# A change to a kernel

A Trainium2 kernel in raw Bass. Each change is traced through the code before it is run; then its result is given, and at the end why.

## The inputs

From the reference program:

~~~python
D_MODEL = 1024
BATCH = 1
SEQ = 512
DEPTH = 1
GRID_W = 64
N_MEM = 256
HEAD_DIM = 64
NA_HEADS = 6
NA_WIDTH = NA_HEADS * HEAD_DIM
NA_WIN_ROWS = 8
NA_WIN_COLS = 16
RW_HEADS = 6
RW_WIDTH = RW_HEADS * HEAD_DIM
DECAY_LORA = 64
AAA_LORA = 64
GATE_LORA = 128
MEM_HEADS = 4
MEM_WIDTH = MEM_HEADS * HEAD_DIM
N_BRANCH = 3
N_EXPERTS = 16
EC_CAPACITY = 2
EXPERT_FF = 2 * D_MODEL
RMS_EPS = 1e-6
GN_EPS = 64e-5
IN_WIDTHS = (NA_WIDTH, NA_WIDTH, NA_WIDTH, RW_WIDTH, RW_WIDTH, RW_WIDTH, DECAY_LORA, AAA_LORA, GATE_LORA, MEM_WIDTH, D_MODEL, D_MODEL, D_MODEL)
D_IN = sum(IN_WIDTHS)
CHUNK = 64
MIX_A_WIDTH = D_MODEL // 2
MIX_B_WIDTH = D_MODEL - MIX_A_WIDTH
A_GROUPS = 8
A_GROUP_DIM = MIX_A_WIDTH // A_GROUPS
A_BLOCK = 128
B_HEADS = 8
B_HEAD_DIM = MIX_B_WIDTH // B_HEADS
B_LEFT_CHUNKS = 8
B_BAND = (B_LEFT_CHUNKS + 1) * CHUNK
REL_CLIP = 128
PEER_HEADS = 8
PEER_NKEYS = 128
PEER_EXPERTS = PEER_NKEYS * PEER_NKEYS
PEER_QDIM = 256
PEER_HALF = PEER_QDIM // 2
EPS = 1e-6
def setup_inputs(seed=0):
    out = dict(first_inputs(seed))
    for name, value in second_inputs(seed + 1).items():
        if name != "x":
            out[name + "_2"] = value
    return out
def setup_inputs(seed=0):
    import zlib
    import numpy as np
    out = dict(_drawn_inputs(seed))
    spreads = {}
    factors = {'norm_mix_g': 3.11,
     'norm_mem_g': 8.0,
     'na_rpb': 5.493,
     'rw_mu_w': 7.635,
     'rw_w2': 2.843,
     'rw_a0': 3.193,
     'rw_k_k': 27.675,
     'rw_k_a': 4.714,
     'rw_ln_g': 23.326,
     'rw_ln_b': 18.137,
     'norm_ffn_g': 3.375,
     'ln_mix_g_2': 3.97,
     'gmlp_norm_g_2': 20.282,
     'q_norm_g_2': 8.0,
     'k_norm_g_2': 8.0,
     'rel_bias_2': 24.149,
     'ln_ffn_g_2': 64.0,
     'gmlp_b_s_2': 3.545}
    for name, (base, spread) in spreads.items():
        noise = np.random.default_rng([zlib.crc32(name.encode()), seed]).standard_normal(out[name].shape)
        drawn = base * np.exp(spread * noise) if base else spread * noise
        out[name] = jnp.asarray(drawn.astype(out[name].dtype))
    for name, factor in factors.items():
        out[name] = (out[name] * factor).astype(out[name].dtype)
    return out
~~~

## The kernel

This version passes the check below. Parts that the changes do not touch are left out, as marked.

~~~python
import itertools
import math
import numpy as np
import concourse.bass as bass
from concourse import mybir
F32, F32R, I32, U32 = mybir.dt.float32, mybir.dt.float32r, mybir.dt.int32, mybir.dt.uint32
ACT, ALU, AX = mybir.ActivationFunctionType, mybir.AluOpType, mybir.AxisListType
ADD, SUB, MUL, MAX = ALU.add, ALU.subtract, ALU.mult, ALU.max
C_IDENT, C_ONES, C_M4, C_LVL, C_EYE, C_HEADS, C_SPREAD, C_SCAN, C_BD, C_IOTA, C_WM, C_EM, C_ES, C_END = (
    0, 128, 256, 512, 896, 960, 992, 1280, 1792, 1920, 2432, 2560, 2688, 2696)
(K_MIX, K_MEM, K_FFN, K_MIX2, K_FFN2, K_MU, K_MUWA, K_W0, K_A0, K_KK, K_KA, K_RK, K_LNG, K_LNB, K_QN, K_KN, K_END) = (
    0, 8, 16, 24, 32, 40, 58, 60, 66, 72, 75, 78, 81, 84, 87, 88, 89)
# ... lines 13 to 15 left out
NS = 3
# ... lines 17 to 19 left out
class Counts:
    def __init__(self):
        self.point, self.total, self.strict = {}, {}, False
    def set(self, name, sem, n):
        if not self.strict:
            assert self.point.get(name, (sem,))[0] is sem, name
            self.point[name] = (sem, n)
class Engine:
    def __init__(self, e, counts, sem):
        self.e, self.c, self.sems, self.seen = e, counts, sem, {}
        self.sem, self.n, self.link = None, 0, None
    def signals(self, name):
        self.sem, self.n = self.sems[name], 0
    def wait_ge(self, *names):
        for name in names:
            if name in self.c.point:
                self.at_least(*self.c.point[name])
            else:
                assert not self.c.strict, name
    def at_least(self, sem, n):
        if self.seen.get(id(sem), 0) < n:
            self.e.wait_ge(sem, n)
            self.seen[id(sem)] = n
    def own(self):
        if self.n:
            self.at_least(self.sem, self.n if self.link is None else self.link)
    def done(self, inst, name=None):
        inst.then_inc(self.sem, 1)
        self.n += 1
        if name is not None:
            self.mark(name)
    def mark(self, name):
        self.c.set(name, self.sem, self.n)
    def dma(self, out, in_, sem, name):
        s = self.sems[sem]
# ... lines 55 to 64 stand in the diff
        i = self.e.matmul(out, l, r, start=st, stop=sp, skip_group_check=True)
        if name is not None:
            self.done(i, name)
    def tr(self, out, in_, ident, name=None):
        i = self.e.transpose(out, in_, ident[0:in_.shape[0], 0:in_.shape[0]])
        if name is not None:
            self.done(i, name)
    def split(self, out, pairs, name, st=True, sp=True):
        for k, (l, r) in enumerate(pairs):
            end = k == len(pairs) - 1
            self.mm(out, l[0], r[0], st and k == 0, False)
            self.mm(out, l[0], r[1], False, False)
            self.mm(out, l[1], r[0], False, sp and end, name if end else None)
class Lanes(Engine):
# ... lines 79 to 81 left out
    def ts(self, o, a, s1, op, s2=None, op2=None, name=None, free=False):
        free or self.own()
        if op2 is None:
            self.done(self.e.tensor_scalar(o, a, s1, None, op), name)
        else:
            self.done(self.e.tensor_scalar(o, a, s1, s2, op, op2), name)
    def stt(self, o, a, sc, b, o0, o1, name=None, free=False):
        free or self.own()
        self.done(self.e.scalar_tensor_tensor(out=o, in0=a, scalar=sc, in1=b, op0=o0, op1=o1), name)
    def cp(self, o, a, name=None, free=False):
        free or self.own()
        self.done(self.e.tensor_copy(o, a), name)
# ... lines 94 to 102 left out
    def ttr(self, o, a, b, scale, start, o0, o1, acc, name=None, free=False):
        free or self.own()
        self.done(self.e.tensor_tensor_reduce(out=o, in0=a, in1=b, scale=scale, scalar=start, op0=o0, op1=o1, accum_out=acc), name)
# ... lines 106 to 118 left out
    def act(self, o, a, f, name=None, **k):
        self.own()
        self.done(self.e.activation(o, a, f, **k), name)
class Turn:
    def __init__(self, name, ids, first=()):
        self.name, self.ids, self.n, self.first = name, ids, 0, first
    def next(self, tag="", skip=0):
        self.n += skip
        n, k = self.n, len(self.ids)
        self.n += 1
        before = [(self.name, n - k)] if n >= k else list(self.first)
        return self.ids[n % k], (self.name, n), before
def bc(ap, n):
    return ap.to_broadcast(list(ap.shape[:-1]) + [n])
def pair(ap):
    return ap.rearrange("p (a b) -> p a b", a=2)
def block_program(nc, I, O):
    def T(name, off, *shape, dt=F32):
        n = int(np.prod(shape))
        assert off + n <= WORDS, (name, off, shape)
# ... lines 139 to 142 left out
        return a.rearrange("p (" + " ".join(names) + ") -> p " + " ".join(names), **dict(zip(names, shape)))
    def A(name, off, *shape, dt=F32):
        assert D0 + off + int(np.prod(shape)) <= O_TAIL, (name, off, shape)
# ... lines 146 to 148 left out
    PS = [nc.alloc_psum_tensor(f"ps{i}", [128, 512], F32)[:, :] for i in range(8)]
# ... lines 150 to 152 left out
    ident, ones = cons[:, 0:128], cons[:, C_ONES:C_ONES + 128]
# ... lines 154 to 163 left out
    def sp_tile(sp, t, after):
        sp.wait_ge(*after)
        sp.dma(ring[t % NS], I["wt"][t], f"ring{t % NS}", ("tile", t))
# ... lines 167 to 170 left out
    pr, pk, pv = (A(n, 1542 * i, 3, 514) for i, n in enumerate(("p_r", "p_k", "p_v")))
# ... lines 172 to 175 left out
    T1, T3, T4, T5, T2 = (A(n, T1o + 1536 * i, 3, 512) for i, n in enumerate(("rw_t1", "rw_t3", "rw_t4", "rw_t5", "rw_t2")))
# ... lines 177 to 182 left out
    Tm, TT, X1 = (A(n, T1o + 1536 + 384 * i, 6, 64) for i, n in enumerate(("inv_t", "inv_tt", "inv_x")))
# ... lines 184 to 211 left out
        dv.tt(lo, w, hi.bitcast(F32), SUB, name=("wlo", n))
# ... lines 213 to 215 left out
    def pe_start(pe):
        pe.signals("pe_in")
        for i2 in range(2):
            for c in range(8):
                pe.wait_ge("ident", ("xn_a", 2 * i2), ("xn_a", 2 * i2 + 1))
# ... lines 221 to 294 left out
    def po_start(po):
        po.signals("pool_rw")
        po.fill(small[:, 8:9], 1.0, name="one_a")
        po.wait_ge(("hlo", 7), ("tr_h", 7))
# ... lines 299 to 329 left out
        for _ in range(MEM_LAG):
# ... lines 331 to 337 left out
        for half in range(2):
# ... lines 339 to 367 left out
        for _ in range(MEM_LAG - 2):
# ... lines 369 to 415 left out
        ac.act(sc, sc, ACT.Sqrt, name="mem_std")
        for _ in range(MEM_LAG - 1):
# ... lines 418 to 425 left out
        for half in range(2):
# ... lines 427 to 463 left out
        before = iter(())
# ... lines 465 to 473 left out
        for _ in before:
# ... lines 475 to 488 left out
        b, use, before = turn.next()
# ... lines 490 to 534 left out
        b, use, _ = turn.next()
# ... lines 536 to 541 left out
        ac.act(T5, T5, ACT.Exp, scale=-DECAY, name=("e0", d))
        ac.act(T3, T4, ACT.Exp, scale=DECAY, name=("e1", d))
        ac.act(T4, T4, ACT.Exp, scale=-DECAY, name=("e2", d))
# ... lines 545 to 573 left out
        turn.next(skip=5)
# ... lines 575 to 578 left out
        dv.tt(T5, T4, T3, SUB, name=("e0_in", d))
# ... lines 580 to 586 left out
        dv.tt(K, K, P1, MUL, name=("k_new", d))
# ... lines 588 to 594 left out
        dv.tt(T2, T2, T1, MUL, name=("b_vec", d))
# ... lines 596 to 619 left out
    def po_prep(po, d):
        if d == 0:
            po.wait_ge(("evict_in", 10), ("proj", 10))
        else:
            po.wait_ge(("y_ps", 0, 7), ("state", 0, 7))
        po.fill(SS[0], 0.0, name=("zero_state", d))
# ... lines 626 to 638 left out
    def pe_matrix(pe, turn, d, j):
# ... lines 640 to 682 left out
        for n in range(1, 6):
# ... lines 684 to 691 left out
            for g in range(2):
                b, use, before = turn.next()
                pe.wait_ge(("x", d, j, n, g), ("tt", d, j, n - 1, g), *before)
                for i in range(3):
                    for q in range(2):
                        x, tt = X1[HALF[1 - q], 3 * g + i, :], TT[HALF[1 - q], 3 * g + i, :]
                        last = (i, q) == (2, 1)
# ... lines 699 to 702 left out
        b, use, before = turn.next()
# ... lines 704 to 721 left out
        b, use, before = turn.next()
# ... lines 723 to 758 left out
        b, use, _ = turn.next()
# ... lines 760 to 771 left out
        b, use, _ = turn.next()
# ... lines 773 to 789 left out
        for _ in range(4):
# ... lines 791 to 795 left out
        level(dv, BT[1], slice(0, 6), 1, M4, name=("masked", d, j, 1))
# ... lines 797 to 825 left out
    def pe_chunks(pe, turn, d, j):
        M4, ATok, At, U0 = bufs(j)
        for q in range(2):
# ... lines 829 to 832 left out
            for e in range(2):
                b, use, before = turn.next()
                pe.wait_ge(("at", d, j, q), ("state", d, n - 1) if n else ("zero_state", d), *before)
# ... lines 836 to 909 left out
        for _ in range(6):
# ... lines 911 to 960 left out
    def halve(dv, src, hi, lo, name=None):
        dv.cp(hi, src)
        dv.tt(lo, src, hi.bitcast(F32), SUB, name=name)
# ... lines 964 to 1019 left out
        ps, use, before = out_bank(("var",))
# ... lines 1021 to 1058 left out
        ps, use, _ = out_bank(("var",))
# ... lines 1060 to 1080 left out
        ac.act(N5, lg, ACT.Sigmoid, name="sig_g")
# ... lines 1082 to 1205 left out
    def ac_btile(ac, m, tile, taken, n0=0):
# ... lines 1207 to 1337 left out
    def ac_norm(ac, i, junk, sq, col0=0, of=None):
# ... lines 1339 to 1342 left out
        ac.act(q, q, ACT.Sqrt, name=(sq, "std", i))
# ... lines 1344 to 1373 left out
    GA = [L(f"ga{i}", 4096 * i, 4096) for i in range(4)]
    GW = [T(f"gw{i}", O_RING + 4096 * i, 4096) for i in range(4)]
    slots = GW[0:1] + GA + GW[1:4]
# ... lines 1377 to 1397 left out
        return next(n for n in range(192) if n not in EXTRA and turn_of(n) == r)
# ... lines 1399 to 1416 left out
    def po_moe(po):
        po.signals("pool_moe")
        for i in range(4):
            po.wait_ge(("xn1", i))
            po.dma(h_dram.rearrange("(a p) f -> p a f", p=128)[:, i, :], XN1[:, i, :], f"h_stored{i // 2}", ("h_stored", i))
        for c in range(8):
            if c == 0:
                po.wait_ge("route_end", ("h_stored", 1), ("h_stored", 3))
            if c == 1:
                po.wait_ge(("moe", 3))
            if c >= 2:
                po.wait_ge(("x_ps", c - 2))
            po.gather(XE[c % 2], h_dram, ii8[:, c:c + 1], f"xe{c % 2}", ("xe", c))
    def pe_moe(pe):
# ... lines 1431 to 1434 left out
        for _ in range(5):
# ... lines 1436 to 1440 left out
        for _ in range(3):
# ... lines 1442 to 1453 left out
        for c in range(8):
            for fh in range(2):
# ... lines 1456 to 1469 left out
                for f4 in range(2):
                    b, use, before = xt.next()
                    f0 = 8 * fh + 4 * f4
                    pe.wait_ge(("gated", c, fh), *before)
# ... lines 1474 to 1533 left out
        dv.cp(ii8, ti8, name="route_end")
# ... lines 1535 to 1573 left out
        ac.act(lgt, lgt, ACT.Exp, name="exp_r")
        xt = Turn("moe_x", XBK)
        xt.next()
        b, use, _ = xt.next()
# ... lines 1578 to 1604 left out
    def M(name, off, *shape, dt=F32):
        assert off + int(np.prod(shape)) <= WORDS - D0, (name, off, shape)
        return T(name, D0 + off, *shape, dt=dt)
# ... lines 1608 to 1626 left out
    TILES = 22
    Q0, K0, V0, GV0, GU0, O0, P0 = 0, 2, 4, 6, 8, 10, 14
# ... lines 1629 to 1636 left out
    def sp_tile2(sp, s):
# ... lines 1638 to 1641 left out
        elif s < 15:
            sp.wait_ge(("used", 8))
        elif s < 17:
            sp.wait_ge(("used", 27 - s))
        else:
            sp.wait_ge(("used", s - 2))
        sem = f"early{s - 13}" if s in (13, 14) else f"ring{(s + 1) % NS if s < 13 else s % 2}"
        sp.dma(place2(s), I["wt2"][SEQ[s] if s < 10 else s % TILES], sem, ("tile2", s))
# ... lines 1650 to 1710 left out
        yield from ((key, b) for key, b in ((("out", 6), 7), (("out", 7), 6), (("out", 8), 7), (("o", 0), 6), (("out", 9), 6), (("o", 1), 7),
                                            (("o", 2), 6), (("o", 3), 7), (("sp", 0), 6), (("sp", 1), 7)))
# ... lines 1713 to 1726 left out
    def pe_first(pe, few):
# ... lines 1728 to 1760 left out
        def rows_of_query(i):
            b, use, before = few.next()
            w = w8(place2(P0))
            pe.wait_ge(("tile2", P0), ("f_t", i, 0), ("f_t", i, 1), *before)
# ... lines 1765 to 1830 left out
        for j in range(2):
            ps, use, before = FIRST["gu", j]
            pe.wait_ge(("gu", 0), before)
# ... lines 1834 to 1856 left out
        b, use, before = few.next()
        w = w8(place2(P0 + 1))
        pe.wait_ge(("tile2", P0 + 1), ("f_t", 1, 0), ("f_t", 1, 1), *before)
# ... lines 1860 to 1866 left out
    def ac_first(ac, few):
        ac.signals("act_mix2")
        sc = st8[:, 8:10]
        def out(s):
# ... lines 1871 to 1874 left out
            ac.wait_ge(("used", s), "n_inv")
# ... lines 1876 to 1879 left out
        def high(s):
            ac.wait_ge(("tile2", s), ("used", s - 2))
# ... lines 1882 to 1895 left out
        ac.act(W2S[1][0], w8(place2(1)), ACT.Copy, name=("w2hi", 1))
# ... lines 1897 to 1941 left out
        ac.act(sc, sc, ACT.Sqrt, name=("gv_std", 0))
# ... lines 1943 to 1951 left out
        ac.act(q, q, ACT.Sqrt, name=("x3", "std", 0))
# ... lines 1953 to 1959 left out
        def rows_of_query(i):
            b, use, _ = few.next()
            ac.wait_ge(("used", P0) if i else ("qrow_ps", 0))
# ... lines 1963 to 1981 left out
        for half in (1, 0):
# ... lines 1983 to 1987 left out
        ac.act(q, q, ACT.Sqrt, scale=1.0 / 1024, bias=EPS_C, name=("x3", "std", 1))
        ac.wait_ge(("x3", "inv", 1))
# ... lines 1990 to 1993 left out
        b, use, _ = few.next()
        ac.wait_ge(("used", P0 + 1))
# ... lines 1996 to 2034 left out
        dv.ts(QS_C, col(K_QN), 0.125, MUL, name="q_scale")
# ... lines 2036 to 2111 left out
        for half in range(2):
# ... lines 2113 to 2119 left out
        for half in range(2):
# ... lines 2121 to 2131 left out
        ps, use, _ = FIRST["f", 0, 1]
# ... lines 2133 to 2145 left out
        dv.tt(XN[0], XN[0], rowb, MUL, name=("xn3g", 0))
        for _ in head:
            pass
        dv.wait_ge(("f_ps0", 1, 1))
        dv.tt(XN[1], XN[1], rowb, MUL, name=("xn3g", 1))
        few.next(skip=6)
    UNITS = [(h, j) for h in range(8) for j in range(2)]
    def pe_pass(pe, p, turn, wide):
# ... lines 2154 to 2158 left out
        def project(m):
            b, use, before = wide.next()
            pe.wait_ge(("tile2", TILES * p + m), ("g", p, 5), ("g", p, 7), *before)
# ... lines 2162 to 2165 left out
        for _ in range(4):
# ... lines 2167 to 2188 left out
        for u in range(19):
# ... lines 2190 to 2203 left out
            if u in (15, 16):
                j = u - 15
                b, use, before = turn.next()
                pe.wait_ge(("gu", p, j), *before)
# ... lines 2208 to 2227 left out
        for m in range(O0, P0):
            b, use, before = turn.next()
            w = w8(place2(TILES * p + m))
            for j in range(2):
                pe.wait_ge(("tile2", TILES * p + m), ("aT", p, 7), ("aG", p, 1), *before)
# ... lines 2233 to 2247 left out
    def ac_pass(ac, p, turn, wide):
# ... lines 2249 to 2251 left out
        def out(m, dst, f, done, between=()):
# ... lines 2253 to 2256 left out
            ac.wait_ge(("used", TILES * p + m))
            if m == GV0:
                ac.wait_ge(("used", P0 + 7))
# ... lines 2260 to 2297 left out
        for j in range(2):
            b, use, _ = turn.next()
            ac.wait_ge(("qk_ps", p, 1, j))
            ac.act(k2_[:, :, 128 * (2 * p + j):128 * (2 * p + j) + 128], PS[b].rearrange("p (a b) -> p a b", a=4), ACT.Copy,
                   scale=col(K_KN), name=use)
# ... lines 2303 to 2356 left out
        ac.act(q, q, ACT.Sqrt, name=("x3_both", "std", p))
# ... lines 2358 to 2362 left out
    def dv_pass(dv, p, turn, wide):
# ... lines 2364 to 2382 left out
        def features(name, src, dst, kcol):
            for c2 in range(4):
                b, use, _ = turn.next()
                if c2 % 2:
                    dv.wait_ge((src, p, c2))
                    for c in (2 * c2, 2 * c2 + 1):
                        dv.ts(dst[:, c, :], PS[b][:, 256 * (c % 2):256 * (c % 2) + 256], col(kcol + c), MUL, name=(name, p, c))
# ... lines 2390 to 2392 left out
        def head_norm(x):
# ... lines 2394 to 2396 left out
            dv.wait_ge(("used", O0))
            dv.tt(sq.rearrange("p (a b) -> p a b", a=2), w, w, MUL)
            dv.reduce(hs, sq.rearrange("p (a b) -> p a b", b=64), ADD)
            dv.ts(hs, hs, 1.0 / 64, MUL, 1e-6, ADD, name=("qk_var", p, x))
# ... lines 2401 to 2416 left out
        for j in range(2):
            b, use, _ = turn.next()
            dv.wait_ge(("qk_ps", p, 0, j))
            dv.ts(q2[:, :, 128 * j:128 * j + 128], PS[b].rearrange("p (a b) -> p a b", a=4), col(K_QN), MUL, 0.125, MUL, name=use)
# ... lines 2421 to 2427 left out
        for u in range(19):
# ... lines 2429 to 2438 left out
            if u == 10:
                dv.wait_ge(("gv_sq", p, 1))
                dv.ts(sc, sc, 1.0 / 512, MUL, 1e-6, ADD, name=("gv_var", p))
            if u == 11:
                dv.wait_ge(("gv_std", p))
                dv.recip(sc, sc)
                for j in range(2):
                    dv.wait_ge("gate_gain")
                    dv.stt(uv[:, j, 0, :], uv[:, j, 0, :], sc[:, j:j + 1], grow, MUL, MUL, name=("gv_n", p, j))
            if u in (12, 13):
# ... lines 2449 to 2454 left out
                dv.tt(uv[:, j, 1, :], uv[:, j, 1, :], tmp, MUL, name=("gu", p, j))
            if u in (15, 16):
                turn.next()
            if 1 <= u <= 16:
# ... lines 2459 to 2463 left out
                dv.ts(P, P, l, MUL, name=("prob", p, w))
            if 2 <= u < 18:
                turn.next()
            if u >= 4 and u % 2 == 0:
                h = u // 2 - 2
                orow = slice(64 * (h % 2), 64 * (h % 2) + 64)
                b, use, _ = turn.next()
                dv.wait_ge(("o_ps2", p, h))
                dv.cp(aT[orow, 4 + h // 2, :], PS[b][orow, 0:256], name=use)
                dv.mark(("aT", p, h))
            yield
        for m in range(O0, P0):
# ... lines 2476 to 2478 left out
            dv.wait_ge(("used", TILES * p + m))
# ... lines 2480 to 2487 left out
        dv.ts(q, q, 1.0 / 1024, MUL, 1e-6, ADD, name=("x3_both", "var", p))
# ... lines 2489 to 2491 left out
        for j, i in enumerate((a, b_)):
            dv.ts(XN[i], X[:, i, :], q[:, j:j + 1], MUL, name=("xn3", i))
# ... lines 2494 to 2498 left out
    st_, siu, sif = M("top_s", 22784, 2, 16), M("top_i", 22816, 2, 16, dt=U32), M("top_if", 22848, 2, 16)
    posu, pai = M("pos", 22880, 16, dt=U32), M("pos_2", 22896, 2, 16, dt=U32)
    pf, e12, oh = M("pos_f", 22928, 2, 16), M("pick_i", 22960, 2, 16), M("onehot", 22992, 2, 16, 16)
# ... lines 2502 to 2507 stand in the diff
    EARLY = [M(f"gb{i}", 29744 + 2048 * i, 2048) for i in range(5)] + [M("gb5", 2048, 2048)]
# ... lines 2509 to 2537 stand in the diff
                    owed.append(("q", 0, p))
                    p += 1
                if done % 18 == 1 and owed:
                    yield owed.pop(0)
                g, step = done // STEPS, done % STEPS
                if step == 20 and g < 31:
                    yield ("s", (g + 1) // 8, (g + 1) % 8)
                if step == 24 and g < 31:
# ... lines 2546 to 2560 stand in the diff
                yield ("m",)
            if 0 <= n - 190 < 48 and (n - 190) % 6 == 0:
# ... lines 2563 to 2569 stand in the diff
            sp.dma(O.rearrange("(a p) f -> p a f", p=128)[:, i, :], X[:, i, :], "out", ("stored", i))
        for half in range(2):
            q = slice(512 * half, 512 * half + 512)
            sp.wait_ge(("last_end", half))
            sp.dma(O.rearrange("(a p) f -> p a f", p=128)[:, 3, q], X[:, 3, q], "out", ("stored", 3 + half))
    def second_turns():
        left = [last_of[b] for b in (0, 1, 2, 3, 6, 7)]
        return Turn("b2b", [0, 1, 2], left), Turn("b2w", [3], left), left
    def pe_peer(pe):
        few = few_turn()
        pe_first(pe, few)
        pe.signals("pe_peer")
        turn, wide, left = second_turns()
        second = pe_pass(pe, 1, turn, wide)
        for ev in peer_order():
            if ev[0] == "m":
                next(second, None)
            elif ev[0] == "p":
                p, m = ev[1:]
                s = TILES * p + P0 + m
                b, use, before = few.next()
                w = w8(place2(s))
                pe.wait_ge(("tile2", s), *([("f", p, 5), ("f", p, 7)] if p else [("f_t", 1, 1)]), *before)
                for a in range(2):
                    for k in range(8):
                        pe.mm(PS[b][:, 256 * a:256 * a + 256], w[:, k, 128 * a:128 * a + 128], fT[:, k, :], k == 0, k == 7,
                              ("used", s) if a and k == 7 else None)
            elif ev[0] == "s":
                i, h = ev[1:3]
                b, use, before = few.next()
                pe.wait_ge(("query", i // 2, h), "sub_keys", *before)
                for q in range(2):
# ... lines 2602 to 2630 stand in the diff
                for r in range(2):
# ... lines 2632 to 2639 stand in the diff
        ac.act(soft[:, i % 2, 16 * h:16 * h + 16], best[:, h, :], ACT.Exp, bias=low[:, g:g + 1], accum_out=tot[:, g:g + 1], name=("soft", i, h))
    def ac_peer(ac):
        few = few_turn()
        ac_first(ac, few)
        ac.signals("act_peer")
        turn, wide, _ = second_turns()
        second, banks = ac_pass(ac, 1, turn, wide), {}
        for ev in peer_order():
            if ev[0] == "n":
                next(second, None)
            elif ev[0] in ("p", "s"):
                banks[ev] = few.next()
            elif ev[0] == "q":
                p, m = ev[1:]
                b, use, _ = banks[("p", p, m)]
                ac.wait_ge(("used", TILES * p + P0 + m))
                ac.act(QT[p][:, 2 * m:2 * m + 2, :], pair(PS[b]), ACT.Copy, name=use)
                ac.mark(("query", p, m))
            elif ev[0] == "t":
                i, h = ev[1:]
# ... lines 2660 to 2662 left out
                    ac.wait_ge(("sc_free", i, h - 2) if h >= 2 else ("sc_free", i - 1, h + 6))
                ac.act(sc4[:, h % 2, :, :], PS[b][:, 0:256].rearrange("p (a b) -> p a b", a=2), ACT.Copy, name=use)
                ac.mark(("score", i, h))
            elif ev[0] == "c":
# ... lines 2667 to 2692 stand in the diff
    def dv_choose(dv, i, h):
        S_ = sc4[:, h % 2, :, :]
        g = 8 * i + h
        dv.wait_ge(("score", i, h))
        for q in range(2):
            dv.max8(st_[:, q, 0:8], S_[:, q, :])
            yield
            dv.index8(siu[:, q, 0:8], st_[:, q, 0:8], S_[:, q, :])
            yield
            dv.strike8(S_[:, q, :], st_[:, q, 0:8], S_[:, q, :], -3.0e38)
            yield
            dv.max8(st_[:, q, 8:16], S_[:, q, :])
# ... lines 2705 to 2711 stand in the diff
        yield
        if i:
            dv.wait_ge(("soft", i - 1, h))
        dv.max8(best[:, h, 0:8], cand)
# ... lines 2716 to 2724 left out
        dv.ts(low[:, g:g + 1], best[:, h, 0:1], -1.0, MUL, name=("low", i, h))
        yield
        dv.ts(pai[:, 0, :], posu, 4, ALU.logical_shift_right)
        yield
        dv.ts(pai[:, 1, :], posu, 15, ALU.bitwise_and)
        yield
        dv.cp(pf, pai)
        yield
        dv.tt(oh, pf.rearrange("p a (b c) -> p a b c", c=1).to_broadcast([128, 2, 16, 16]),
              io16.rearrange("p (c a) b -> p c a b", c=1).to_broadcast([128, 2, 16, 16]), ALU.is_equal)
        yield
        dv.tt(oh, oh, sif.rearrange("p a (c b) -> p a c b", c=1).to_broadcast([128, 2, 16, 16]), MUL)
# ... lines 2737 to 2743 stand in the diff
        yield
        e = soft[:, i % 2, 16 * h:16 * h + 16]
        dv.ts(e, e, inv[:, g:g + 1], MUL, name=("inv", i, h))
        yield
    def dv_peer(dv):
        few = few_turn()
        dv_first(dv, few)
        dv.signals("dve_peer")
        turn, wide, _ = second_turns()
        second = dv_pass(dv, 1, turn, wide)
        head, step = None, dv.n
        for ev in peer_order():
            if ev[0] == "n":
                next(second, None)
            elif ev[0] == "c":
                i, h, s = ev[1:]
                if s == 0:
                    head = dv_choose(dv, i, h)
                dv.link = step
                next(head)
                step = dv.n
                dv.link = None
# ... lines 2766 to 2774 stand in the diff
                for half in range(2):
                    x = X[:, i, 512 * half:512 * half + 512]
                    dv.tt(x, x, PS[VB[half]], ADD, name=("rows_end", i), free=True)
        few.n += sum(ev[0] in ("p", "s") for ev in peer_order())
        b = [few.next()[0] for _ in range(2)]
        dv.link = None
        for half in range(2):
            x = X[:, 3, 512 * half:512 * half + 512]
# ... lines 2783 to 2795 stand in the diff
        pe_mid(pe)
        pe_merge(pe)
        pe_moe(pe)
# ... lines 2799 to 2813 left out
    def po_program(po):
        po_start(po)
        po_rw(po)
        po_moe(po)
        po_peer(po)
    def sp_program(sp):
# ... lines 2820 to 2827 left out
        for name, n in sorted(sp.c.total.items()):
# ... lines 2829 to 2885 left out
def layouts(a):
# ... lines 2887 to 2889 left out
    order = list(range(9, 20)) + list(range(0, 9)) + [20, 21]
# ... lines 2891 to 2922 left out
    idx = np.where(ok, np.clip(p - x, -128, 128) + 128, 257)
# ... lines 2924 to 2937 left out
def kernel(**inputs):
# ... lines 2939 to 2942 left out
    I = {k: nc.dram_tensor("in_" + k, v.shape, mybir.dt.from_np(v.dtype), kind="ExternalInput").ap() for k, v in arrays.items()}
# ... lines 2944 to 2947 left out
~~~

## The check

Each version is built for the chip and then run in the instruction-level simulator with its race detector on. The run must end, and the outputs must be finite and agree with the reference within bounds. A version can fail by a data race, a semaphore race, a deadlock, NaN or inf, wrong values, a read of memory that it has not written, or a refusal by the build. The simulator fills memory that was never written with NaN and refuses most reads of bytes that still belong to an earlier tile.

## Change 1, to the kernel above

~~~diff
--- before.py
+++ after.py
@@ -55,10 +55,14 @@
         self.c.total[sem] = self.c.total.get(sem, 0) + 16
         self.e.dma_start(out, in_).then_inc(s, 16)
         self.c.set(name, s, self.c.total[sem])
-    def gather(self, out, table, idx, sem, name):
+    def gather(self, out, table, idx, sem, name, last=None):
         s = self.sems[sem]
         self.c.total[sem] = self.c.total.get(sem, 0) + 16
-        self.e.indirect_dma_start(out, None, table, bass.IndirectOffsetOnAxis(ap=idx, axis=0)).then_inc(s, 16)
+        at = bass.IndirectOffsetOnAxis(ap=idx, axis=0)
+        if last is None:
+            self.e.indirect_dma_start(out, None, table, at).then_inc(s, 16)
+        else:
+            self.e.indirect_dma_start(out, None, table, at, bounds_check=last, oob_is_err=False).then_inc(s, 16)
         self.c.set(name, s, self.c.total[sem])
 class Tensor(Engine):
     def mm(self, out, l, r, st=True, sp=True, name=None):
@@ -2502,6 +2506,7 @@
     eidx = [M(f"eidx{i}", 28208 + 128 * i, 128, dt=I32) for i in range(2)]
     soft, dots = M("soft", 28464, 2, 128), M("dots", 28720, 2, 128)
     sc4, best = M("score", 28976, 2, 2, 128), M("best", 29488, 8, 16)
+    far = M("far", 29616, 4)
     diag = [T(f"diag{i}", o, 128) for i, o in enumerate((1792, 1936, 2064, 2192))]
     low, tot, inv = (small[:, 64 + 32 * n:96 + 32 * n] for n in range(3))
     io16 = cons[:, C_IOTA:C_IOTA + 16].rearrange("p (a b) -> p a b", a=1)
@@ -2509,29 +2514,83 @@
     MIDDLE = [M(f"gb{6 + i}", o, 2048) for i, o in enumerate((10240, 12288, 16384))]
     THIRD = T("gb9", O_RING, 2048)
     LATE = [T(f"gb{10 + i}", O_RING + 2048 * (NS - 1 - i), 2048) for i in range(2)] + [M("gb12", 18432, 2048)]
-    STEPS, GROW, ADD_LAG, LAST = 27, 244, 2, 504
+    STEPS, GROW, ADD_LAG, LAST, WHOLE = 27, 244, 2, 504, 496
+    NO_GELU, FAR = -11.0, 65536.0
     VB = [6, 7]
-    ROW_BUFFERS = [(t, 0, None) for t in EARLY[2:]] + [(THIRD, 0, ("used", 10)), (EARLY[0], 0, ("used", 13)), (EARLY[1], 0, ("used", 14))]
-    ROW_BUFFERS += [(t, 172, ("used", TILES + P0 - 1)) for t in MIDDLE]
-    ROW_BUFFERS += [(t, GROW, ("used", 2 * TILES - 1)) for t in LATE]
-    def row_slots():
-        held, slots = [None] * len(ROW_BUFFERS), []
-        for n in range(512):
-            s = min((held[s] is not None, held[s] if held[s] is not None else s, s) for s, (_, first, _) in enumerate(ROW_BUFFERS) if n >= first)[2]
-            slots.append((s, ROW_BUFFERS[s][2] if held[s] is None else ("sum", held[s])))
+    halves = I["peer_uv"].rearrange("e (t d) -> (e t) d", t=2)
+    EARLY_USED = [("used", 13), ("used", 14)]
+    U_PIECES = [(EARLY[2][:, 0:1024], 0, None), (EARLY[3][:, 0:1024], 0, None), (EARLY[4][:, 0:1024], 0, None),
+                (EARLY[0][:, 0:1024], 0, EARLY_USED[0]), (EARLY[1][:, 0:1024], 0, EARLY_USED[1])]
+    V_PIECES = [(EARLY[2][:, 1024:2048], 0, None), (EARLY[3][:, 1024:2048], 0, None), (EARLY[4][:, 1024:2048], 0, None),
+                (EARLY[0][:, 1024:2048], 0, EARLY_USED[0]), (EARLY[1][:, 1024:2048], 0, EARLY_USED[1])]
+    PAIRED = [EARLY[2], EARLY[3], EARLY[4], EARLY[0], EARLY[1]]
+    ROWS_OF = [(EARLY[5], 0, None), (THIRD, 0, ("used", 10))]
+    for t, first, freed in [(t, 172, ("used", TILES + P0 - 1)) for t in MIDDLE] + [(t, GROW, ("used", 2 * TILES - 1)) for t in LATE]:
+        if t is MIDDLE[0] or t is LATE[0]:
+            ROWS_OF.append((t, first, freed))
+        else:
+            U_PIECES.append((t[:, 0:1024], first, freed))
+            V_PIECES.append((t[:, 1024:2048], first, freed))
+            PAIRED.append(t)
+    def whole(n):
+        return n % 4 == 0 or n >= WHOLE
+    def quad(n):
+        return range(n - n % 4, n - n % 4 + 4)
+    def places(rows, pieces, end):
+        held, out = [None] * len(pieces), {}
+        for n in rows:
+            s = min((held[s] is not None, rows.index(held[s]) if held[s] is not None else s, s)
+                    for s, (_, first, _) in enumerate(pieces) if n >= first)[2]
+            out[n] = (s, pieces[s][2] if held[s] is None else (end, held[s]), held[s] is None)
             held[s] = n
-        return slots
-    ROW_SLOTS = row_slots()
-    def row_group(n):
-        return (n,) if n < GROW or n >= LAST else (n, n + 1)
+        return out, held
+    SPLIT = [n for n in range(512) if not whole(n)]
+    U_AT, u_last = places(SPLIT, U_PIECES, "dot")
+    V_AT, v_last = places(SPLIT, V_PIECES, "sum")
+    W_AT, w_last = places([n for n in range(WHOLE) if whole(n)], ROWS_OF, "sum")
+    TAIL = [(t, ("sum", w_last[s]), f"gw{s}", w_last[s]) for s, (t, _, _) in enumerate(ROWS_OF)]
+    TAIL += [(t, ("sum", v_last[s]), f"gv{s}", v_last[s]) for s, t in enumerate(PAIRED)]
+    TAIL.sort(key=lambda t: t[3])
+    def tail_at(n):
+        t, freed, sem, _ = TAIL[(n - WHOLE) % len(TAIL)]
+        return t, sem, freed if n - WHOLE < len(TAIL) else ("sum", n - len(TAIL))
+    def u_of(n):
+        if n >= WHOLE:
+            return tail_at(n)[0][:, 0:1024]
+        return ROWS_OF[W_AT[n][0]][0][:, 0:1024] if whole(n) else U_PIECES[U_AT[n][0]][0]
+    def v_of(n):
+        if n >= WHOLE:
+            return tail_at(n)[0][:, 1024:2048]
+        return ROWS_OF[W_AT[n][0]][0][:, 1024:2048] if whole(n) else V_PIECES[V_AT[n][0]][0]
+    def gated(g):
+        return g < WHOLE // 4 and not any(V_AT[n][2] for n in quad(4 * g) if not whole(n))
+    def sums_after(n):
+        g, j = n // 4, n % 4
+        if n >= LAST:
+            k = n - LAST
+            return [[500, 501], [502, 503], [504, 505], [506, 507]][k] if k < 4 else [n]
+        if g == WHOLE // 4 + 1:
+            return [[493], [494, 495], [496, 497], [498, 499]][j]
+        early, out = 4 * (g - 1), []
+        if j == 0:
+            if g >= 1 and early % 128 != 0 or early == 0 and g == 1:
+                out.append(early)
+        elif g >= 2:
+            out.append(4 * (g - 2) + j)
+        if j == 3 and early % 128 == 0 and g >= 2:
+            out.append(early)
+        return out
+    SUMS = [m for n in range(512) for m in sums_after(n)]
+    assert sorted(SUMS) == list(range(512)) and all(a // 128 <= b // 128 for a, b in zip(SUMS, SUMS[1:]))
+    SUM_AT = {m: q for q, m in enumerate(SUMS)}
+    ROW_ENDS = [SUMS[127], SUMS[255], SUMS[383], LAST - 1]
+    assert SUMS[LAST - 1] == LAST - 1
     def peer_order():
         done, p, owed = STEPS, 2, []
         pass_rows = [24 + 31 * k // 10 for k in range(-1, 52)]
-        n = 0
-        while n < 512:
-            group = row_group(n)
+        for n in range(512):
             ahead = 16 + min(8, n) + max(0, min(8, (n - 8) // 4))
-            need = min(32 * STEPS, STEPS * (ahead + group[-1]) // 16) if n > 2 else STEPS
+            need = min(32 * STEPS, STEPS * (ahead + n) // 16) if n > 2 else STEPS
             while done < need:
                 if done >= STEPS + 2 and done % 18 == 11 and p < 8:
                     yield ("p", 0, p)
@@ -2546,15 +2605,18 @@
                     yield ("t", (g + 1) // 8, (g + 1) % 8)
                 yield ("c", g // 8, g % 8, step)
                 done += 1
-            for m in group:
-                yield ("u", m)
-            yield ("w", group)
-            if group[-1] == LAST - 1 or group[-1] % 128 == 127 and group[-1] < LAST:
-                yield ("out", group[-1] // 128)
-            if 127 < n < LAST and n % 128 == ADD_LAG:
-                yield ("add", n // 128 - 1)
-            if n == LAST + ADD_LAG:
-                yield ("add", 3)
+            yield ("u", n)
+            if n % 4 == 3 or n >= LAST:
+                yield ("k", n)
+            for m in sums_after(n):
+                yield ("w", m)
+                q = SUM_AT[m]
+                if q == LAST - 1 or q % 128 == 127 and q < LAST:
+                    yield ("out", q // 128)
+                if 127 < q < LAST and q % 128 == ADD_LAG:
+                    yield ("add", q // 128 - 1)
+                if q == LAST + ADD_LAG:
+                    yield ("add", 3)
             if n - 3 in pass_rows:
                 yield ("n",)
             if n in pass_rows:
@@ -2563,7 +2625,6 @@
                 yield ("p", 1, (n - 190) // 6)
             if 0 <= n - 194 < 48 and (n - 194) % 6 == 0:
                 yield ("q", 1, (n - 194) // 6)
-            n = group[-1] + 1
     def sp_peer(sp):
         for i in range(3):
             sp.wait_ge(("rows_end", i))
@@ -2602,29 +2663,31 @@
                     pe.mm(PS[b][:, 128 * q:128 * q + 128], QT[i // 2][:, 2 * h + q, 128 * (i % 2):128 * (i % 2) + 128], sk[:, 2 * h + q, :],
                           name=("score_ps", i, h) if q else None)
             elif ev[0] == "w":
-                for n in ev[1]:
-                    i, k = n // 128, n % 128
-                    rows_ = buf_of(n)
-                    if n >= LAST:
-                        if n == LAST:
-                            ends = [few.next() for _ in range(2)]
-                            pe.wait_ge(*ends[0][2], *ends[1][2])
-                        pe.wait_ge(("diag", n))
-                        for half in range(2):
-                            for r in range(2):
-                                q = slice(64 * r, 64 * r + 64)
-                                pe.mm(PS[ends[half][0]][q, :], diag[n % 4][q, q], rows_[q, 1024 + 512 * half:1536 + 512 * half],
-                                      n == LAST, n == 511, ("sum", n) if half and r else ("sum_half", n) if r else None)
-                        continue
+                n = ev[1]
+                i, at = n // 128, SUM_AT[n]
+                v, dg = v_of(n), diag[at % 4]
+                if n >= LAST:
+                    if n == LAST:
+                        ends = [few.next() for _ in range(2)]
+                        pe.wait_ge(*ends[0][2], *ends[1][2])
                     pe.wait_ge(("diag", n))
-                    if k == 0:
-                        pe.wait_ge(*left if i == 0 else [("rows_end", i - 1)])
                     for half in range(2):
                         for r in range(2):
-                            to = r if half == 0 else 1 - r
-                            pe.mm(PS[VB[half]][64 * to:64 * to + 64, :], diag[n % 4][64 * r:64 * r + 64, 64 * r:64 * r + 64],
-                                  rows_[64 * r:64 * r + 64, 1024 + 512 * half:1536 + 512 * half], k == 0, k == 127 or n == LAST - 1,
-                                  ("sum", n) if half and r else None)
+                            q = slice(64 * r, 64 * r + 64)
+                            pe.mm(PS[ends[half][0]][q, :], dg[q, q], v[q, 512 * half:512 * half + 512],
+                                  n == LAST, n == 511, ("sum", n) if half and r else ("sum_half", n) if r else None)
+                    continue
+                pe.wait_ge(("diag", n))
+                if not whole(n):
+                    pe.wait_ge(("v_row", n))
+                if at % 128 == 0:
+                    pe.wait_ge(*left if i == 0 else [("rows_end", i - 1)])
+                for half in range(2):
+                    for r in range(2):
+                        to = r if half == 0 else 1 - r
+                        pe.mm(PS[VB[half]][64 * to:64 * to + 64, :], dg[64 * r:64 * r + 64, 64 * r:64 * r + 64],
+                              v[64 * r:64 * r + 64, 512 * half:512 * half + 512], at % 128 == 0, n == ROW_ENDS[i],
+                              ("sum", n) if half and r else None)
             elif ev[0] == "out":
                 i = ev[1]
                 pe.wait_ge(("crossed", i))
@@ -2632,8 +2695,6 @@
                     to = 1 - r
                     pe.mm(PS[VB[1]][64 * to:64 * to + 64, :], ident[64 * r:64 * r + 64, 64 * r:64 * r + 64],
                           XN[min(i, 2)][64 * r:64 * r + 64, 512:1024], name=("total", i) if r else None)
-    def buf_of(n):
-        return ROW_BUFFERS[ROW_SLOTS[n][0]][0]
     def soft_of(ac, i, h):
         g = 8 * i + h
         ac.wait_ge(("low", i, h))
@@ -2667,26 +2728,27 @@
                 i, h, s = ev[1:]
                 if s == 20:
                     soft_of(ac, i, h)
-            elif ev[0] == "u":
+            elif ev[0] == "k":
                 n = ev[1]
-                group = row_group(n if n < GROW or n >= LAST else n - n % 2)
-                if n == group[-1]:
-                    i, k = group[0] // 128, group[0] % 128
-                    d = dots[:, i % 2, k:k + len(group)]
-                    ac.wait_ge(("dot", n))
-                    ac.act(d, d, ACT.Gelu_apprx_tanh, name=("gelu", n))
+                first = n if n >= LAST else n - 3
+                i, k = first // 128, first % 128
+                d = dots[:, i % 2, k:k + n - first + 1]
+                ac.wait_ge(("mask", n // 4) if n < WHOLE else ("dot", n))
+                ac.act(d, d, ACT.Gelu_apprx_tanh, name=("gelu", n))
             elif ev[0] == "w":
-                for n in ev[1]:
-                    i, k = n // 128, n % 128
-                    d = dots[:, i % 2, k:k + 1]
-                    ac.wait_ge(("inv", i, k // 16))
-                    ac.act(d, d, ACT.Copy, scale=soft[:, i % 2, k:k + 1], name=("weight", n))
-                    if n >= 4:
-                        ac.wait_ge(("sum", n - 4))
-                    ac.act(diag[n % 4], ident, ACT.Copy, scale=d, name=("diag", n))
+                n = ev[1]
+                i, k, at = n // 128, n % 128, SUM_AT[n]
+                d = dots[:, i % 2, k:k + 1]
+                ac.wait_ge(("inv", i, k // 16))
+                if n < WHOLE:
+                    ac.wait_ge(("mask", n // 4))
+                ac.act(d, d, ACT.Copy, scale=soft[:, i % 2, k:k + 1], name=("weight", n))
+                if at >= 4:
+                    ac.wait_ge(("sum", SUMS[at - 4]))
+                ac.act(diag[at % 4], ident, ACT.Copy, scale=d, name=("diag", n))
             elif ev[0] == "out":
                 i = ev[1]
-                ac.wait_ge(("sum", min(128 * i + 127, LAST - 1)), ("dot", 128 * min(i, 2) + 127))
+                ac.wait_ge(("sum", ROW_ENDS[i]), ("dot", 128 * min(i, 2) + 127))
                 if i == 3:
                     ac.wait_ge(("total", 2))
                 ac.act(XN[min(i, 2)][:, 512:1024], PS[VB[1]], ACT.Copy, name=("crossed", i))
@@ -2705,7 +2767,7 @@
             yield
             dv.index8(siu[:, q, 8:16], st_[:, q, 8:16], S_[:, q, :], name=("sc_free", i, h))
             yield
-        dv.cp(sif, siu)
+        dv.ts(sif, siu, 2.0, MUL)
         yield
         dv.tt(cand.rearrange("p (a b) -> p a b", a=16), bc(st_[:, 0, :].rearrange("p (a b) -> p a b", b=1), 16),
               st_[:, 1, :].rearrange("p (a b) -> p a b", a=1).to_broadcast([128, 16, 16]), ADD)
@@ -2737,7 +2799,12 @@
         yield
         dv.reduce(e12, oh, ADD)
         yield
-        dv.stt(eidx[i % 2][:, 16 * h:16 * h + 16], e12[:, 0, :], 128.0, e12[:, 1, :], MUL, ADD, name=("eidx", i, h))
+        dv.stt(eidx[i % 2][:, 16 * h:16 * h + 16], e12[:, 0, :], 128.0, e12[:, 1, :], MUL, ADD)
+        w_ = eidx[i % 2][:, 16 * h:16 * h + 16]
+        if (i, h) != (3, 7):
+            w_ = w_[:, 0:16:4]
+        dv.link = dv.n
+        dv.ts(w_, w_, 0.5, MUL, name=("eidx", i, h))
         yield
         dv.wait_ge(("soft", i, h))
         dv.recip(inv[:, g:g + 1], tot[:, g:g + 1])
@@ -2766,9 +2833,22 @@
             elif ev[0] == "u":
                 n = ev[1]
                 i, k = n // 128, n % 128
-                u = buf_of(n)[:, 0:1024]
+                u = u_of(n)
                 dv.wait_ge(("row", n), ("xn3g", i))
                 dv.ttr(u, u, XN[i], 1.0, 0.0, MUL, ADD, dots[:, i % 2, k:k + 1], name=("dot", n), free=True)
+            elif ev[0] == "k" and ev[1] < WHOLE:
+                n = ev[1]
+                i, k = n // 128, n % 128 - 3
+                d, e = dots[:, i % 2, k:k + 4], eidx[i % 2][:, k:k + 4]
+                if gated(n // 4):
+                    s4 = soft[:, i % 2, k:k + 4]
+                    dv.wait_ge(("inv", i, k // 16))
+                    dv.ts(far, d, NO_GELU, ALU.is_le, FAR, MUL)
+                    dv.stt(e, far, 1.0, e, ADD, ADD, name=("v_idx", n // 4))
+                    dv.stt(s4, d, NO_GELU, s4, ALU.is_gt, MUL, name=("mask", n // 4))
+                else:
+                    dv.ts(e, e, 1.0, ADD, name=("v_idx", n // 4))
+                    dv.mark(("mask", n // 4))
             elif ev[0] == "add":
                 i = ev[1]
                 dv.wait_ge(("total", i))
@@ -2783,13 +2863,41 @@
             dv.wait_ge(("sum", 511) if half else ("sum_half", 511))
             dv.tt(x, x, PS[b[half]], ADD, name=("last_end", half))
     def po_peer(po):
-        for n in range(512):
+        def u_row(n):
             i, k = n // 128, n % 128
-            s, freed = ROW_SLOTS[n]
             po.wait_ge(("eidx", i, k // 16))
+            at = eidx[i % 2][:, k:k + 1]
+            if n >= WHOLE:
+                t, sem, freed = tail_at(n)
+                po.wait_ge(freed)
+                po.gather(t, I["peer_uv"], at, sem, ("row", n))
+            elif whole(n):
+                s, freed, _ = W_AT[n]
+                if freed is not None:
+                    po.wait_ge(freed)
+                po.gather(ROWS_OF[s][0], I["peer_uv"], at, f"gw{s}", ("row", n))
+            else:
+                s, freed, _ = U_AT[n]
+                if freed is not None:
+                    po.wait_ge(freed)
+                po.gather(u_of(n), halves, at, f"gu{s}", ("row", n))
+        def v_row(n):
+            i, k = n // 128, n % 128
+            s, freed, _ = V_AT[n]
+            po.wait_ge(("v_idx", n // 4))
             if freed is not None:
                 po.wait_ge(freed)
-            po.gather(buf_of(n), I["peer_uv"], eidx[i % 2][:, k:k + 1], f"gb{s}", ("row", n))
+            po.gather(v_of(n), halves, eidx[i % 2][:, k:k + 1], f"gv{s}", ("v_row", n), 2 * 16384 - 1 if gated(n // 4) else None)
+        for n in quad(0):
+            u_row(n)
+        for g in range(WHOLE // 4):
+            for n in quad(4 * g + 4):
+                u_row(n)
+            for n in quad(4 * g):
+                if not whole(n):
+                    v_row(n)
+        for n in range(WHOLE + 4, 512):
+            u_row(n)
     def pe_program(pe):
         pe_start(pe)
         pe_rw(pe)
~~~

### Trace

1. Hunks in order.
- `gather` gains `last`, giving a bounded gather with `oob_is_err=False`.
- `far`, 4 words at 29616.
- The row buffers are split into U halves, V halves and whole rows. `places`, `sums_after`, `SUMS` and `SUM_AT` are new, and `peer_order` emits `u` per row, `k` after each quad (per row from `LAST`) and `w` per entry of `sums_after(n)`.
- PE: `w` follows `SUMS`, `diag[at % 4]`, banks VB 6 and 7, and `v_row` waits.
- `buf_of` is removed.
- ACT: gelu per quad on `k`, weight and diag per `w`, and `ROW_ENDS` in the `out` wait.
- DVE: `sif` doubled, part of `eidx` halved, and a `k` event writing `far`, `eidx` and `soft`.
- Pool: semaphores `gu*`, `gv*`, `gw*`; `u_row` and `v_row` interleaved by quad.

2. Do the indices name the right rows? `sif = 2*siu`, so the one-hot picks give 2·e1 and 2·e2, and `eidx` becomes 2·(128·e1+e2). `halves` is `(e t) d`, so U is row 2e and V is row 2e+1. Columns 0, 4, 8 and 12 are halved by `w_[:, 0:16:4]`, matching `whole(n)`. Head (3,7) covers n = 384+112 = 496 to 511 and is halved in full, matching `WHOLE = 496`. The values stay far below 2^24, where the fp32 ALU is exact. The in-place halving follows the `stt` with `dv.link = dv.n`, so `own()` waits for it. Indices are right.

3. Can a skipped gather put NaN into PSUM? With d <= -11 the index gains 65537 and exceeds 32767, so nothing lands. `gated` demands that no split row of the quad has a first use of its V slot, so an older finite row stays there. The mask `(d > -11) * s4` zeroes its weight. ACT waits `("mask", n // 4)` before gelu and before the weight. No NaN arises here.

4. Is the rewrite of `eidx` in `k` ordered against the Pool reads? It touches columns k..k+3. DVE has waited `("row", n)` for all four, so those gathers have landed. The V gathers of these columns wait `("v_idx", n // 4)`. The next quad's U gathers read other columns.

5. Does `far` fit? `best` ends at 29488+128 = 29616 and `gb0` starts at 29744, so four words fit between those two. Other tiles are declared in lines left out, so that cannot be settled.

6. Are the `inv` waits on DVE satisfiable in its own order? `need` is at least 27·(16+n)/16, so head n//16 has run all 27 steps before `k` of row n. `dv_choose` gains no yield. That wait is met.

7. Run `sums_after`. n=4 gives [0]; n=5,6,7 give nothing; n=8 gives [4]; n=9,10,11 give 1,2,3; n=12 gives [8]. From n=8 to n=131 each row gives one sum, so 125 have been emitted by n=131, whose own sum is 4·30+3 = 123. At n=132, g=33 and early=128, so nothing is emitted. Rows 133 and 134 give 125 and 126. n=135 gives 127 and then 128. So `SUM_AT[127] = 127` and `SUM_AT[128] = 128`. n=136 (g=34, early=132) gives [132] at q=129, and n=137 gives [129] at q=130. At the end, `n=500..507` emit 493 up to 507 in order, 503 falls at position 503, and the assertions hold.

8. Whole-row slots: before n=172 `ROWS_OF` offers two, `EARLY[5]` and `THIRD`. Row 0 takes slot 0, row 4 slot 1, row 8 slot 0 with `("sum", 0)`. Each later row waits for the sum of the row eight before it. Early trip: row 8 needs sum 0, emitted at n=4, after `k` of row 3. ACT needs only `mask` 0 for it, and the U rows of quad 0 are issued, so Pool goes on.

9. Is the same wait met at the token-group boundary? Row 136 has slot 0 (136/4 = 34, even), last held by 128. Pool executes `po.wait_ge(freed)` with `("sum", 128)` before the gather that sets `("row", 136)`.

10. PE at `w` 128 has `at = 128`, so `at % 128 == 0` and i=1. It executes `pe.wait_ge(... [("rows_end", i - 1)])`, that is `("rows_end", 0)`, before the matmul that signals `("sum", 128)`. No earlier instruction carries that name.

11. Who signals `("rows_end", 0)`? DVE does, at event `("add", 0)`. That event is yielded when `q % 128 == ADD_LAG` with q > 127, so at q=130. By step 7, q=130 comes in the iteration n=137. DVE therefore meets `("u", 136)` and `("u", 137)` first, and `("u", 136)` executes `dv.wait_ge(("row", n), ...)` with n=136. The engine's waits run in program order, so the add cannot be reached before row 136 has arrived.

12. Close the circle: DVE waits for row 136; Pool withholds row 136 until sum 128; PE withholds sum 128 until `rows_end` 0; DVE issues `rows_end` 0 only after row 136. Could another slot serve row 136? `MIDDLE[0]` has first=172, so it cannot. Could lag or timing help? Every link is a semaphore wait in a fixed program, so it cannot. The old code had the same lag of 2 rows, but row 130 did not need sum 128, because at least seven buffers rotated. Here q=130 lies past the whole row that reuses the slot.

13. Remaining places. ACT `out` waits `("sum", ROW_ENDS[0])` = sum 127 and `("dot", 127)`, both reachable. The split V rows of quad 31 are issued before the U rows of quad 33, so sums 125 to 127 complete. Diag reuse waits `SUMS[at - 4]`, which matches `diag[at % 4]`. The creation of semaphores `gu`, `gv` and `gw` is in lines left out; 9+9+4 of them are needed.

14. Weighing: indices, masking and stale rows hold on the printed lines. The four-link cycle at row 136 exists on every schedule. A build objection to unseen allocations is only possible. The forecast is a hang at the first boundary between groups of 128 rows.

Verdict before the run: it deadlocks (chance of passing: 4 in 100).

### Result

The version failed with a data race.

~~~text
RaceCondition: Single-core race (core 0)
READ(small_51) without proper synchronization with prior op WRITE(small_51) which is DVE instruction #1094, but this READ is only synchronized with DVE instructions through #1091.
Prior Instruction I-15038 : DVE Reciprocal wait:S[act_mix2]>=100 out=[dt.float32@small_51_set+128:[[192, 128], [1, 1]]] in=[dt.float32@small_51_set+96:[[192, 128], [1, 1]]]  update:S[dve_mix2]++1
Current Instruction I-15039 : DVE TensorScalarPtr out=[dt.float32@soft_228_set:[[256, 128], [1, 16]]] in=[dt.float32@soft_228_set:[[256, 128], [1, 16]], dt.float32@small_51_set+128:[[192, 128], [1, 1]]] op0=AluOpType.mult reverse0=False op1=AluOpType.bypass reverse1=False apply_transpose=False is_tensor_scalar_addr=False is_scalar_tensor_tensor=False is_tensor_tensor_scan=False negate_second_output=False  update:S[dve_mix2]++1
~~~

## Trying a fix

The message says that DVE TensorScalarPtr, `dv.ts(e, e, inv...)`, reads word 128 of `small`, written by Reciprocal #1094, while ordered only through DVE #1091. The added `dv.link = dv.n` in `dv_choose` is never taken back. `dv_peer` resets `link` each step, but `dve_mix2` puts this head likely in `dv_first`, which drains `head` with a bare loop. There `own()` keeps waiting for the old count. `signals` would carry it onto `dve_peer` too. A repair must restore the caller's `link`; doing so beside the halving serves every caller.

The cycle of steps 9 to 12 is also real and lies behind: row 136, sum 128, `rows_end` 0, row 136. With `ADD_LAG` 0 the add comes at n=135; 1 would still follow row 136.

~~~diff
--- before.py
+++ after.py
@@ -2515,5 +2515,5 @@
     THIRD = T("gb9", O_RING, 2048)
     LATE = [T(f"gb{10 + i}", O_RING + 2048 * (NS - 1 - i), 2048) for i in range(2)] + [M("gb12", 18432, 2048)]
-    STEPS, GROW, ADD_LAG, LAST, WHOLE = 27, 244, 2, 504, 496
+    STEPS, GROW, ADD_LAG, LAST, WHOLE = 27, 244, 0, 504, 496
     NO_GELU, FAR = -11.0, 65536.0
     VB = [6, 7]
@@ -2804,6 +2804,8 @@
         if (i, h) != (3, 7):
             w_ = w_[:, 0:16:4]
+        held = dv.link
         dv.link = dv.n
         dv.ts(w_, w_, 0.5, MUL, name=("eidx", i, h))
+        dv.link = held
         yield
         dv.wait_ge(("soft", i, h))
~~~

With `link` restored, the read of `inv` waits for the reciprocal in either caller. With the add at position 128, DVE needs only rows through 135 before `rows_end` 0, and those gathers precede the wait for sum 128. At the end, add 3 moves to position 504, after `total` 3 at 503. No tile or semaphore is added. The remaining risk is `far` against tiles left out, or a further race in the split gathers. Chance of passing: 72 in 100.

The patched version passed the check.

The run confirms that the two hunks together pass; the patched version was not run on a chip. Restoring `dv.link` cures the race. No run showed the cycle or tested either hunk alone, so `ADD_LAG` 0 rests on the trace's recount. It gives up the two rows of dots that DVE could run before waiting for `total` at each of the first three adds, and one row at the fourth, where `("u", 506)` still comes before add 3; the printed code needs that only at the first boundary. Placing the head in `dv_first` is inferred: word 128 of `small` is `inv` of head (0, 0), which `peer_order` never yields because `done` starts at `STEPS`, but the lines that create this head are left out.

## Why change 1 failed

The deciding rule, from the message and `own()`, is that a VectorE instruction that reads what an earlier VectorE instruction wrote needs a wait that reaches its writer, or an explicit drain between the two. Before the change the head likely ran with `link` at None, so each instruction waited for the newest count.

A chip would probably be harmed too: the Trainium skill's VectorE page measured a `[P,1]` statistic from `tensor_reduce`, read as the next op's scalar without a semaphore, as stale every time; a reciprocal is a different writer.

The trace in hindsight. Step 2 stopped short. It said "The in-place halving follows the `stt` with `dv.link = dv.n`, so `own()` waits for it", which is true of that one instruction, and did not ask how long the assignment lasts. Step 6 walked `dv_choose` again and counted only yields.

Steps 7 and 9 to 11 recount correctly. In step 8, "ACT needs only `mask` 0" leaves out ACT's wait for `("inv", 0, 0)`, which does not change its conclusion. Step 12 closes the cycle; its "it cannot" holds of timing, while a smaller `ADD_LAG` does break the cycle. That cycle follows from the printed code, but no run showed it, since the race stopped the check earlier. In the patched version row 136 still reuses the slot of row 128, but the add now comes at `n=135`, before DVE meets row 136. Step 14 ranked the cycle first without reaching the earlier fault.

To carry over. When a change assigns a tracker field such as `dv.link` inside a generator, follow every caller that drives the generator, and check what the next `own()` after the assignment waits for where the caller does not reset the field.
